# A change to a kernel

A Trainium2 kernel in raw Bass. Each change is traced through the code before it is run; then its result is given, and at the end why.

## The inputs

From the reference program:

~~~python
D_MODEL = 1024
BATCH = 1
SEQ = 1024
DEPTH = 2
D_MIX = D_MODEL
HEAD_DIM = 64
NSA_WIDTH = D_MIX // 2
CONV_WIDTH = D_MIX - NSA_WIDTH
N_HEADS = NSA_WIDTH // HEAD_DIM
N_KV = 2
GROUP = N_HEADS // N_KV
N_CONV_GROUPS = CONV_WIDTH // HEAD_DIM
KV_W = N_KV * HEAD_DIM
N_BRANCH = 3
ROT_DIM = HEAD_DIM // 4
ROPE_THETA = 500000.0
CMP_LEN = 32
CMP_STRIDE = 16
CMP_HIDDEN = 128
SEL_BLOCK = 64
N_SEL = 8
WINDOW = 512
Q_BLOCK = 64
CONV_K = 3
D_FF = 2816
EPS = 1e-6
N_IN = NSA_WIDTH + 6 * KV_W + N_HEADS * N_BRANCH + 3 * CONV_WIDTH
kernel_name = "hymba_nsa_shortconv_convffn_adaln"
_drawn_inputs = setup_inputs
def setup_inputs(seed: int = 0) -> dict:
    key = jax.random.key(seed)
    ks = jax.random.split(key, 24)
    f32 = jnp.float32
    def nrm(k, shape, scale):
        return jax.random.normal(k, shape, f32) * scale
    x = nrm(ks[0], (BATCH, SEQ, D_MODEL), 1.0)
    c = nrm(ks[1], (BATCH, D_MODEL), 1.0)
    offs = jax.random.randint(ks[2], (BATCH, 1), 0, 4096, dtype=jnp.int32)
    positions = (offs + jnp.arange(SEQ, dtype=jnp.int32)[None, :]).astype(jnp.int32)
    return {
        "x": x,
        "c": c,
        "positions": positions,
        "w_mod": nrm(ks[3], (DEPTH, D_MODEL, 6 * D_MODEL), 0.5 * D_MODEL ** -0.5),
        "b_mod": nrm(ks[4], (DEPTH, 6 * D_MODEL), 0.02),
        "norm1_g": 1.0 + nrm(ks[5], (DEPTH, D_MODEL), 0.02),
        "w_in": nrm(ks[6], (DEPTH, D_MODEL, N_IN), D_MODEL ** -0.5),
        "cmp_pe_k": nrm(ks[7], (DEPTH, CMP_LEN, HEAD_DIM), 0.1),
        "cmp_w1_k": nrm(ks[8], (DEPTH, CMP_LEN * HEAD_DIM, CMP_HIDDEN), (CMP_LEN * HEAD_DIM) ** -0.5),
        "cmp_w2_k": nrm(ks[9], (DEPTH, CMP_HIDDEN, HEAD_DIM), CMP_HIDDEN ** -0.5),
        "cmp_pe_v": nrm(ks[10], (DEPTH, CMP_LEN, HEAD_DIM), 0.1),
        "cmp_w1_v": nrm(ks[11], (DEPTH, CMP_LEN * HEAD_DIM, CMP_HIDDEN), (CMP_LEN * HEAD_DIM) ** -0.5),
        "cmp_w2_v": nrm(ks[12], (DEPTH, CMP_HIDDEN, HEAD_DIM), CMP_HIDDEN ** -0.5),
        "conv_w": nrm(ks[13], (DEPTH, CONV_K, CONV_WIDTH), CONV_K ** -0.5),
        "grp_g_attn": 1.0 + nrm(ks[14], (DEPTH, NSA_WIDTH), 0.02),
        "grp_g_conv": 1.0 + nrm(ks[15], (DEPTH, CONV_WIDTH), 0.02),
        "w_out": nrm(ks[16], (DEPTH, D_MIX, D_MODEL), D_MIX ** -0.5),
        "norm2_g": 1.0 + nrm(ks[17], (DEPTH, D_MODEL), 0.02),
        "ffn_up": nrm(ks[18], (DEPTH, D_MODEL, 2 * D_FF), D_MODEL ** -0.5),
        "ffn_conv": nrm(ks[19], (DEPTH, CONV_K, 2 * D_FF), CONV_K ** -0.5),
        "ffn_down": nrm(ks[20], (DEPTH, D_FF, D_MODEL), D_FF ** -0.5),
        "final_g": 1.0 + nrm(ks[21], (D_MODEL,), 0.02),
    }
def setup_inputs(seed=0):
    import zlib
    import numpy as np
    out = dict(_drawn_inputs(seed))
    spreads = {}
    factors = {'norm1_g': 4.631,
     'cmp_pe_k': 8.0,
     'grp_g_attn': 8.0,
     'grp_g_conv': 8.0,
     'norm2_g': 6.64,
     'final_g': 7.461,
     'cmp_pe_v': 2.969}
    for name, (base, spread) in spreads.items():
        noise = np.random.default_rng([zlib.crc32(name.encode()), seed]).standard_normal(out[name].shape)
        drawn = base * np.exp(spread * noise) if base else spread * noise
        out[name] = __import__('jax').numpy.asarray(drawn.astype(out[name].dtype))
    for name, factor in factors.items():
        out[name] = (out[name] * factor).astype(out[name].dtype)
    return out
~~~

## The kernel

This version passes the check below. Parts that the changes do not touch are left out, as marked.

~~~python
from contextlib import ExitStack
# ... lines 2 to 7 stand in the diff
ACT = mybir.ActivationFunctionType
AX = mybir.AxisListType.X
P = 128
D = 1024
KD = D // P
S = 1024
HS = 512
NT = S // P
DEPTH = 2
HD = 64
NH = 8
NKV = 2
# ... lines 20 to 26 stand in the diff
EPS = 1e-6
BIG = -1e30
SCALE = HD ** -0.5
ROUND = 1.5 * 2.0 ** 23
TWO_PI = 6.283185307179586
# ... lines 32 to 34 left out
NVG = 2 * P + 3 * NH
GATE = 2 * P
PB_MOD, P_N1, P_N2, P_GA, P_GC, P_CW, P_T2 = 0, 48, 56, 64, 68, 72, 84
P_T0, P_T1 = 128, 172
# ... lines 39 to 45 stand in the diff
GROUPS = 192
RING = 96
SQ_FIRST, SQ_LAYER = 8, 20
VEC_CONV = 88
VEC_LAYER = 440
class Chain:
    def __init__(self, eng, sem):
        self.eng, self.sem, self.base, self.k, self.stack = eng, sem, 0, 0, []
# ... lines 54 to 58 left out
    def enter(self, iv, per):
        self.stack.append((self.base, self.k, per))
        self.base, self.k = self.base + self.k + iv * per, 0
    def leave(self, n):
        base, k, per = self.stack.pop()
        assert self.k == per, f"{self.sem}: {self.k} increments in a body said to have {per}"
        self.base, self.k = base, k + n * per
# ... lines 66 to 83 left out
def build(nc, x, c, positions, w_mod, b_mod, norm1_g, w_in, cmp_pe_k, cmp_w1_k, cmp_w2_k, cmp_pe_v,
          cmp_w1_v, cmp_w2_v, conv_w, grp_g_attn, grp_g_conv, w_out, norm2_g, ffn_up, ffn_conv,
          ffn_down, final_g, k_f32, k_mask, out):
    with ExitStack() as ctx:
        def sb(name, shape, dt=F32):
            return ctx.enter_context(nc.sbuf_tensor(name, shape, dt))
        def sem(name):
# ... lines 91 to 96 stand in the diff
        kT = big[:, 4:7, :]
        vcT = big[:, 7, :]
        kvpe = big[:, 8:12, :]
        att = big[:, 8:12, :].rearrange("p a (b f) -> p (a b) f", b=2)
        mixc = big[:, 12:16, :]
        cc_s = big[:, 16, :]
        cprod = big[:, 17, :]
        probs = hT[:, 4:6, :]
        probsT = hT[:, 6, :].rearrange("p (r f) -> p r f", r=2)
# ... lines 106 to 115 stand in the diff
        sq = sb("sq", [P, 2, S])
        acc = sb("acc", [P, S])
        rt = sb("rt", [P, S])
        kf = sb("kf", [P, k_f32.shape[1]])
        kb = sb("kb", [P, k_mask.shape[1]], BF16)
        qs = sb("qs", [P, NC, P])
        prow = sb("prow", [P, 3, P])
        prm = sb("prm", [P, NPRM])
        mod = sb("mod", [P, 48])
        gsc = sb("gsc", [P, 2, KD])
# ... lines 126 to 173 left out
        w_in_sem = [sem(f"w_in{i}") for i in range(2)]
        half_done = [sem(f"half_done{i}") for i in range(2)]
        w_used = [sem(f"w_used{i}") for i in range(2)]
# ... lines 177 to 180 left out
        mod_done = sem("mod_done")
# ... lines 182 to 189 left out
        xn_ready = sem("xn_ready")
        h_ready = sem("h_ready")
# ... lines 192 to 231 left out
        att_normed = sem("att_normed")
        attT_done = sem("attT_done")
        attT_ready = sem("attT_ready")
        wo_added = sem("wo_added")
# ... lines 236 to 241 stand in the diff
        fin_turned = sem("fin_turned")
        fin_copied = [sem(f"fin_copied{i}") for i in range(2)]
        out_done = [sem(f"out_done{i}") for i in range(2)]
        mod_part = sem("mod_part")
# ... lines 246 to 248 left out
        block = ctx.enter_context(nc.Block())
        def apart(eng):
            eng.sem_inc(waited, 1)
        @block.sync
        def _(sp):
            def load_mod(l, m, n):
                for b in range(2):
                    sp.wait_ge(wm_used[b], n + 1)
                    sp.dma_start(wm[:, b, :, :], w_mod[l, b * HS:b * HS + HS, bass.ds(m * P, 2 * P)].rearrange(
                        "(k p) f -> p k f", p=P)).then_inc(wm_in[b], 16)
            def load_w(slot, n, w, l, col, row0=0, nk=KD):
                sp.wait_ge(w_used[slot], n + 1)
                src = w[l, row0:row0 + nk * P, bass.ds(col, P)].rearrange("(k p) f -> p k f", p=P)
                sp.dma_start(wr[:, slot, 0:4, :], src[:, 0:4, :]).then_inc(w_in_sem[slot], 16)
                sp.dma_start(wr[:, slot, 4:nk, :], src[:, 4:nk, :]).then_inc(w_in_sem[slot], 16)
            sp.dma_start(crow[0:8, :], c.rearrange("o (k f) -> (o k) f", f=P)).then_inc(const_in, 16)
            sp.dma_start(crow[8:16, :], final_g.rearrange("(k f) -> k f", f=P)).then_inc(const_in, 16)
            sp.dma_start(kf[:, :], k_f32).then_inc(const_in, 16)
# ... lines 267 to 275 left out
            with sp.Fori(0, DEPTH) as l:
# ... lines 277 to 292 left out
                ml, wl = l * M_LAYER + M_FIRST, l * W_LAYER
                with sp.Fori(0, 2) as t:
                    for s in range(2):
                        sp.wait_ge(w_used[s], wl + W_Q + t + 1)
                        for g in range(2):
                            sp.dma_start(wr[:, s, :, 64 * g:64 * g + 64],
                                         w_in[l, :, bass.ds((t * 2 + s) * HD + 256 * g, HD)].rearrange(
                                             "(k p) f -> p k f", p=P)).then_inc(w_in_sem[s], 16)
# ... lines 301 to 304 left out
                for n in range(8):
                    s, w1 = n % 2, (cmp_w1_k, cmp_w1_v)[n // 4]
                    sp.wait_ge(w_used[s], wl + W_C1 + n // 2 + 1)
                    for h in range(2):
                        sp.dma_start(wr[64 * h:64 * h + 64, s, :, :],
                                     w1[l, (n % 4) * 512:(n % 4) * 512 + 512, :].rearrange(
                                         "(t d) f -> d t f", d=HD)).then_inc(w_in_sem[s], 16)
                sp.dma_start(wv[:, :, 0:P], w_in[l, :, COL_VS:COL_VS + P].rearrange(
                    "(k p) f -> p k f", p=P)).then_inc(wv_in, 16)
                sp.dma_start(wv[:, :, P:NVG], w_in[l, :, COL_VW:COL_VW + NVG - P].rearrange(
                    "(k p) f -> p k f", p=P)).then_inc(wv_in, 16)
                with sp.Fori(0, 2) as t:
                    for n in range(6):
                        col = COL_CONV + (512, 1024, 0)[n % 3] + (n // 3) * P
                        load_w(n % 2, wl + t * 3 + (W_CV + n // 2), w_in, l, t * (2 * P) + col)
                        if n < 4:
                            load_mod(l, t * 8 + (32 + 2 * n), ml + t * 4 + (8 + n))
                with sp.Fori(0, 4) as t:
# ... lines 323 to 336 stand in the diff
                    sp.dma_start(out[0, bass.ds((t * 2 + s) * P, P), :], raw[:, s, :]).then_inc(out_done[s], 16)
            for s in range(2):
                sp.wait_ge(out_done[s], 16 * 4)
        @block.tensor
        def _(pe):
            for s in range(2):
                pe.sem_inc(w_used[s], 1)
            pe.sem_inc(prow_turned, 1)
            pe.sem_inc(mod_done, 1)
            pe.sem_inc(t_done, 1)
            pe.sem_inc(pv_done, 1)
            pe.sem_inc(cs_done, 1)
            def mod_pair(n, col0):
                pe.wait_ge(wm_used[1], n + 2)
                for s in range(2):
                    mm = pe.matmul(ps[:, 7, bass.ds(col0 + s, 1)], accm[:, s * P:s * P + P], ones[:, 0:1],
                                   start=True, stop=True)
                mm.then_inc(mod_done, 1)
            def gemm(slot, n, rhs, nk=KD, before=None, after=None):
                pe.wait_ge(w_in_sem[slot], (n + 1) * 32)
                for hf in range(2):
                    for k in range(nk):
                        if before is not None and hf == 0:
                            before(k)
                        mm = pe.matmul(ps[:, 2 * slot + hf, :], wr[:, slot, k, :],
                                       rhs(k)[:, hf * HS:hf * HS + HS], start=(k == 0), stop=(k == nk - 1))
                    mm.then_inc((half_done, w_used)[hf][slot], 1)
                    if after is not None:
                        after(hf)
            def sum_squares(n):
                pe.wait_ge(sq_added, n + 2)
                for hf in range(2):
                    mm = pe.matmul(ps[:, 4 + hf, :], ones, acc[:, hf * HS:hf * HS + HS], start=True, stop=True)
# ... lines 370 to 372 left out
            with pe.Fori(0, 4) as t:
                for s in range(2):
                    pe.wait_ge(x_in[s], t * 16 + 16)
                    pe.wait_ge(x_kept[s], t + 1)
                    for k in range(KD):
                        mm = pe.transpose(ps[:, 2 * s + k // 4, (k % 4) * P:(k % 4) * P + P],
# ... lines 379 to 382 left out
            def scores(l, i, c, j):
                g, window = j % 2, j // 2
                tiles = key_tiles(i, window)
                nk = len(tiles) * P
                lo, hi = 64 * g, 64 * g + 64
# ... lines 388 to 390 left out
                for b in range((nk + HS - 1) // HS):
# ... lines 392 to 404 left out
                    mm = pe.matmul(bank[:, 0:w], qs[lo:hi, 0, :],
# ... lines 406 to 408 left out
            def turn(l, i, c, j):
                tiles = key_tiles(i, j // 2)
                pe.wait_ge(p_ready, l * JOBS + c * 4 + (16 * i + j + 3))
                for group in range(n_groups(i)):
                    r, before = ring_of(i, j, group)
                    pe.wait_ge(pt_ready[r], l * RING + before(c) + 1)
                    for a in range(4 * group, min(4 * group + 4, len(tiles))):
                        mm = pe.transpose(ps[:, 4 + r, (a % 4) * P:(a % 4) * P + P],
                                          probs[:, j % 2, a * P:a * P + P], ident)
                    mm.then_inc(t_done, 1)
            def weigh(l, i, c, j):
# ... lines 420 to 422 left out
                for group in range(n_groups(i)):
                    r, before = ring_of(i, j, group)
                    pe.wait_ge(pt_ready[r], l * RING + before(c) + 2)
                    for a in range(4 * group, min(4 * group + 4, len(tiles))):
                        mm = pe.matmul(ps[:, 6 + window, bass.ds(c * HD + 256 * g, HD)],
# ... lines 428 to 431 left out
            with pe.Fori(0, DEPTH) as l:
                wl, ml = l * W_LAYER, l * M_LAYER + M_FIRST
# ... lines 434 to 476 left out
                for t in range(NT):
                    if t >= 4:
                        pe.wait_ge(v_copied, l * NT + (t - 3))
                    for k in range(KD):
                        mm = pe.matmul(ps[:, t % 4, 0:NVG], hT[:, k, t * P:t * P + P], wv[:, k, :],
# ... lines 482 to 485 left out
                for kv in range(2):
                    for g in range(2):
                        lhs, rhs = (w2[:, 0, :], hid[:, 0, g, :]) if kv == 0 else (hid[:, 1, g, :], w2[:, 1, :])
                        mm = pe.matmul(ps[64 * g:64 * g + 64, 4 + kv, 0:HD], lhs, rhs, start=True, stop=True)
# ... lines 490 to 493 left out
                with pe.Fori(0, 2) as t:
                    def compressed(p):
                        u, step = p // 3, p % 3
                        n = l * NT + t * 4 + u
                        if step == 0:
                            pe.wait_ge(qsc_ready, n + 1)
                            pe.wait_ge(oc_read, n + 1)
                            for cc in range(NC):
                                for g in range(2):
                                    mm = pe.matmul(ps[:, 4 + g, cc * HD:cc * HD + HD],
# ... lines 504 to 506 left out
                        elif step == 1:
                            pe.wait_ge(pc_ready, n + 1)
                            pe.wait_ge(selT_ready, n + 1)
                            for cc in range(NC):
                                mm = pe.transpose(ps[:, 6, cc * P:cc * P + P],
                                                  pc[:, cc, :, :].rearrange("p g n -> p (g n)"), ident)
                            mm.then_inc(pcT_done, 1)
                        else:
                            pe.wait_ge(pcT_ready, n + 1)
                            for cc in range(NC):
                                for g in range(2):
                                    mm = pe.matmul(ps[:, 4 + g, 256 + cc * HD:256 + cc * HD + HD],
# ... lines 519 to 525 left out
                    for n in range(6):
                        free, count = ((cv_prod, 1), (cv_out, 1), (cc_copied, 1), (cv_prod, 2),
# ... lines 528 to 554 left out
                for k in range(4):
# ... lines 556 to 558 left out
                    for i in range(NT):
                        if k == 0:
                            pe.wait_ge(att_normed, l * NT + (i + 1))
                        mm = pe.transpose(ps[:, 2 * s + i // 4, (i % 4) * P:(i % 4) * P + P],
                                          att[:, i, k * P:k * P + P], ident)
                    mm.then_inc(attT_done, 1)
                pe.wait_ge(attT_ready, l * 4 + 4)
                pe.wait_ge(mixc_ready, l * 4 + 4)
                apart(pe)
                with pe.Fori(0, 4) as t:
                    for s in range(2):
# ... lines 570 to 593 stand in the diff
                if t >= 2:
                    pe.wait_ge(fin_copied[s], t // 2)
                for k in range(KD):
                    if t == 0:
                        pe.wait_ge(fin_ready, k + 1)
                    mm = pe.transpose(ps[:, 2 * s + k // 4, (k % 4) * P:(k % 4) * P + P],
                                      hT[:, k, t * P:t * P + P], ident)
                mm.then_inc(fin_turned, 1)
        @block.scalar
        def _(act):
            act.sem_inc(x_kept[0], 1)
            act.sem_inc(pj_copied, 3)
            act.sem_inc(p_ready, 2)
            act.sem_inc(pt_ready[1], 1)
            def slot(s):
                return ps[:, 2 * s:2 * s + 2, :].rearrange("p b f -> p (b f)")
            def square(src, s, n, ready=None):
                if ready is not None:
                    act.wait_ge(*ready)
                act.wait_ge(sq_added, n + 1)
                apart(act)
                act.activation(sq[:, s, :], src, ACT.Square).then_inc(sq_ready, 1)
# ... lines 616 to 626 stand in the diff
                act.wait_ge(x_turned, t * 2 + 1)
                act.activation(xT[:, :, bass.ds(t * 2 * P, P)],
                               slot(0).rearrange("p (k f) -> p k f", f=P), ACT.Copy).then_inc(x_kept[0], 1)
            act.wait_ge(angle_ready, 2)
# ... lines 631 to 634 left out
            for k in range(KD):
                square(xT[:, k, :], k % 2, k)
            def softmax(l, i, c, j):
                g, window = j % 2, j // 2
                nk = len(key_tiles(i, window)) * P
# ... lines 640 to 644 left out
                act.activation(probs[:, g, 0:nk], slot(g)[:, 0:nk], ACT.Exp, bias=smax[:, g, 1:2], scale=SCALE,
                               accum_out=ssum[:, i % 2, window, bass.ds(c + 4 * g, 1)]).then_inc(p_ready, 1)
            def keep_turned(l, i, c, j):
                for group in range(n_groups(i)):
                    r, _ = ring_of(i, j, group)
                    if r == 1:
                        w = (min(4 * group + 4, len(key_tiles(i, j // 2))) - 4 * group) * P
                        after = groups_through(i, c, j) - n_groups(i) + group + 1
                        act.wait_ge(t_done, l * GROUPS + after + 1)
                        act.wait_ge(pv_done, l * JOBS + c * 4 + (16 * i + j + 1))
                        act.activation(probsT[:, 1, 0:w], ps[:, 5, 0:w], ACT.Copy).then_inc(pt_ready[1], 1)
# ... lines 656 to 674 stand in the diff
                                   scale=-1.0).then_inc(hid_exp, 1)
                    act.wait_ge(hid_ready, l * 2 + kv + 1)
                for t in range(NT):
                    act.wait_ge(v_done, l * NT + (t + 1))
                    act.activation(gate[:, t, :], ps[:, t % 4, GATE:NVG], ACT.Exp, scale=-1.0).then_inc(gate_exp, 1)
                    act.activation(vals[:, t, :], ps[:, t % 4, 0:GATE], ACT.Copy).then_inc(v_copied, 1)
                with act.Fori(0, 2) as t:
                    for p in range(12):
                        n, m = p // 2, p // 2 // 3
                        mm = l * 4 + t * 2 + m
                        if p % 2:
                            if n % 3 == 0:
                                act.wait_ge(w_used[n % 2], wl + t * 3 + (W_CV + n // 2 + 2))
                                act.wait_ge(cv_prod, mm + 1)
                                act.activation(cc_s, slot(n % 2), ACT.Copy).then_inc(cc_copied, 1)
                            elif n % 3 == 1:
                                act.wait_ge(cv_prod, mm + 2)
                                apart(act)
                                act.activation(mixc[:, bass.ds(t * 2 + m, 1), :].rearrange("p a f -> p (a f)"),
                                               cprod, ACT.Identity,
                                               scale=prm[:, bass.ds(t * 2 + (P_CW + 8 + m), 1)]).then_inc(cv_tap, 1)
# ... lines 696 to 729 left out
                for k in range(4):
                    act.wait_ge(attT_done, l * 4 + (k + 1))
                    act.activation(hT[:, k, :], slot(k % 2), ACT.Identity,
                                   scale=prm[:, P_GA + k:P_GA + k + 1]).then_inc(attT_ready, 1)
                with act.Fori(0, 4) as t:
                    for s in range(2):
# ... lines 736 to 758 stand in the diff
                if t >= 2:
                    act.wait_ge(out_done[0], 16 * (t // 2))
                act.activation(raw[:, 0, :], slot(0), ACT.Copy).then_inc(fin_copied[0], 1)
        @block.gpsimd
        def _(pool):
            pool.sem_inc(sq_added, 2)
# ... lines 765 to 773 stand in the diff
                    steps = [(w, w, cact[:, 2, 4 * b:4 * b + 4].unsqueeze(2).to_broadcast([P, 4, 2 * P]), ALU.mult),
                             (w[:, 0:2, :], w[:, 0:2, :], w[:, 2:4, :], ALU.add)]
                    if b == 0:
                        steps += [(accm[:, :], w[:, 0, :], w[:, 1, :], ALU.add)]
                    else:
                        steps += [(w[:, 0, :], w[:, 0, :], w[:, 1, :], ALU.add),
                                  (accm[:, :], accm[:, :], w[:, 0, :], ALU.add)]
                    for dst, in0, in1, op in steps[:-1]:
                        summed.inc(pool.tensor_tensor(dst, in0, in1, op))
                        summed.wait()
                    if b == 1:
                        pool.wait_ge(wm_used[0], n + 2)
                    dst, in0, in1, op = steps[-1]
                    ins = pool.tensor_tensor(dst, in0, in1, op)
                    ins.then_inc(wm_used[b], 1)
# ... lines 789 to 793 left out
            def add(s, n, zeros):
                pool.wait_ge(sq_ready, n + 1)
                pool.wait_ge(sq_added, n + 2)
                pool.wait_ge(acc_zero, zeros)
                pool.tensor_tensor(acc[:, :], acc[:, :], sq[:, s, :], ALU.add).then_inc(sq_added, 1)
# ... lines 799 to 806 left out
            with pool.Fori(0, DEPTH) as l:
                summed.enter(l, 5 * M_LAYER)
                sl, z, ml = l * SQ_LAYER + SQ_FIRST, l * 3, l * M_LAYER + M_FIRST
# ... lines 810 to 814 left out
                with pool.Fori(0, 2) as t:
                    summed.enter(t, 5 * 4)
                    for p in range(12):
                        if p % 3 == 0:
# ... lines 819 to 822 left out
                            pool.tensor_copy(qs[:, :, :], qT[:, :, bass.ds(u * P, P)]).then_inc(qsc_ready, 1)
# ... lines 824 to 829 left out
                apart(pool)
                with pool.Fori(0, NT) as i:
                    with pool.Fori(0, NC) as cc:
                        pool.wait_ge(s_done, l * JOBS + i * 16 + cc * 4 + 1)
                        pool.tensor_copy(qs[:, 0, :], qT[:, bass.ds(cc, 1), bass.ds(i * P, P)].rearrange(
                            "p a f -> p (a f)")).then_inc(qs_ready, 1)
                zero(z + 2)
                with pool.Fori(0, 4) as t:
# ... lines 838 to 849 stand in the diff
            dve.sem_inc(x_kept[1], 1)
            dve.sem_inc(rope_done, 1)
            dve.sem_inc(cv_prod, 1)
            dve.sem_inc(cv_out, 1)
            dve.sem_inc(oc_read, 1)
            dve.sem_inc(selT_ready, 1)
            dve.sem_inc(pt_ready[0], 1)
            dve.sem_inc(o_read, 1)
            dve.sem_inc(s_done, 1)
# ... lines 859 to 864 stand in the diff
                v.inc(ins)
                v.wait()
            def slot(s):
                return ps[:, 2 * s:2 * s + 2, :].rearrange("p b f -> p (b f)")
            def at(t3, k):
                return t3[:, bass.ds(k, 1), :].rearrange("p a f -> p (a f)")
            def inverse_rms(n, count):
                dve.wait_ge(ss_done, n + 1)
                dve.tensor_scalar(rt[:, :], ps[:, 4:6, :].rearrange("p b f -> p (b f)"), 1.0 / count, EPS,
                                  ALU.mult, ALU.add).then_inc(ms_ready, 1)
# ... lines 875 to 885 left out
            dve.tensor_tensor(cact[:, 2, :], cst[:, 0:8], cact[:, 0, :], ALU.mult).then_inc(cact_ready, 1)
            with dve.Fori(0, 4) as t:
                dve.wait_ge(x_turned, t * 2 + 2)
                dve.tensor_copy(xT[:, :, bass.ds((t * 2 + 1) * P, P)],
                                slot(1).rearrange("p (k f) -> p k f", f=P)).then_inc(x_kept[1], 1)
# ... lines 891 to 903 left out
            def row_max(l, i, c, j):
                g = j % 2
                nk = len(key_tiles(i, j // 2)) * P
# ... lines 907 to 909 left out
            def keep_turned(l, i, c, j):
                for group in range(n_groups(i)):
                    r, _ = ring_of(i, j, group)
# ... lines 913 to 938 left out
            with dve.Fori(0, DEPTH) as l:
                v.enter(l, VEC_LAYER)
                wl, ml = l * W_LAYER, l * M_LAYER + M_FIRST
# ... lines 942 to 1108 left out
                dve.tensor_scalar(ssq[:, 1, :], ssq[:, 0, :], 1.0 / 512, EPS, ALU.mult, ALU.add).then_inc(att_ms, 1)
                dve.wait_ge(att_rms, l + 1)
                own(dve.reciprocal(ssq[:, 0, :], ssq[:, 1, :]))
                for i in range(NT):
                    dve.tensor_scalar(att[:, i, :], att[:, i, :], ssq[:, 0, i:i + 1], None,
                                      ALU.mult).then_inc(att_normed, 1)
                with dve.Fori(0, 4) as t:
                    for s in range(2):
                        dve.wait_ge(w_used[s], wl + W_WO + t + 2)
                        xd = at(xT, t * 2 + s)
# ... lines 1119 to 1127 stand in the diff
                        for s in range(2):
                            dve.wait_ge(u_tap, l * (2 * NF) + t * 2 + (2 * f0 + s + 1))
                            for back, tap0 in ((1, P_T1), (2, P_T0)):
                                ins = dve.scalar_tensor_tensor(
                                    out=raw[:, s, back:S], in0=slot(s)[:, 0:S - back],
                                    scalar=prm[:, bass.ds(t + (tap0 + f0 + NF * s), 1)],
                                    in1=raw[:, s, back:S], op0=ALU.mult, op1=ALU.add)
                                if back == 1:
                                    own(ins)
# ... lines 1137 to 1152 stand in the diff
                dve.scalar_tensor_tensor(out=hT[:, k, :], in0=xT[:, k, :], scalar=cst[:, 8 + k:9 + k],
                                         in1=rt[:, :], op0=ALU.mult, op1=ALU.mult).then_inc(fin_ready, 1)
            for t in range(1, NT, 2):
                dve.wait_ge(fin_turned, t + 1)
                if t >= 2:
                    dve.wait_ge(out_done[1], 16 * (t // 2))
                dve.tensor_copy(raw[:, 1, :], slot(1)).then_inc(fin_copied[1], 1)
def shape_constants():
# ... lines 1161 to 1164 left out
    rope = np.zeros((P, P), f32)
# ... lines 1166 to 1211 left out
~~~

## The check

Each version is built for the chip and then run in the instruction-level simulator with its race detector on. The run must end, and the outputs must be finite and agree with the reference within bounds. A version can fail by a data race, a semaphore race, a deadlock, NaN or inf, wrong values, a read of memory that it has not written, or a refusal by the build. The simulator fills memory that was never written with NaN and refuses most reads of bytes that still belong to an earlier tile.

## Change 1, to the kernel above

~~~diff
--- before.py
+++ after.py
@@ -2,6 +2,7 @@
 import concourse.bass as bass
 from concourse import mybir
 F32 = mybir.dt.float32
+F32R = mybir.dt.float32r
 BF16 = mybir.dt.bfloat16
 I32 = mybir.dt.int32
 ALU = mybir.AluOpType
@@ -20,7 +21,7 @@
 NC = NH // NKV
 DFF = 2816
 NF = DFF // P
-ROUNDS = ((0, 8), (8, 7), (15, 7))
+ROUNDS = ((0, 4), (4, 4), (8, 4), (12, 4), (16, 3), (19, 3))
 NCMP = 63
 NBLK = 16
 NSEL = 8
@@ -39,7 +40,10 @@
 P_PEK, P_PEV = 216, 248
 NPRM = 280
 W_LAYER = 52
-W_Q, W_K, W_C1, W_CV, W_WO, W_UP = 0, 2, 4, 8, 14, (18, 30, 41)
+W_Q, W_K, W_C1, W_CV, W_WO, W_FF = 0, 2, 4, 8, 14, 18
+W_ROUND = tuple(sum(nf + 2 for _, nf in ROUNDS[:r]) for r in range(len(ROUNDS)))
+W_FFN = W_LAYER - W_FF
+ADDED = KD * len(ROUNDS)
 M_LAYER = 24
 M_FIRST = 8
 JOBS = NT * NC * 4
@@ -91,6 +95,16 @@
             return ctx.enter_context(nc.semaphore(name))
         ps = ctx.enter_context(nc.psum_tensor("ps", [P, 8, HS], F32))
         xT = sb("xT", [P, KD, S])
+        with ExitStack() as over:
+            def split(name, shape):
+                return over.enter_context(nc.sbuf_tensor(name, shape, F32R))
+            h_lo = split("h_lo", [P, KD, S])
+            y_hi = split("y_hi", [P, 4, S])
+            y_lo = split("y_lo", [P, 4, S])
+            h_hi = split("h_hi", [P, KD, S])
+            w_hi = split("w_hi", [P, 2, S])
+            split("tables", [P, 2, S])
+            w_lo = split("w_lo", [P, 2, S])
         hT = sb("hT", [P, KD, S])
         big = sb("big", [P, 20, S])
         qT = big[:, 0:4, :]
@@ -106,10 +120,9 @@
         wv = big[:, 15:18, :].rearrange("p a f -> p (a f)")[:, 0:KD * NVG].rearrange(
             "p (k f) -> p k f", k=KD)
         vals = big[:, 6:8, :].rearrange("p a (b f) -> p (a b) f", f=2 * P)
-        ycat = big[:, 0:8, :]
         cosT, sinT = big[:, 18, :], big[:, 19, :]
+        wr = sb("wr", [P, 2, KD, P])
         gate = sb("gate", [P, NT, 3 * NH])
-        wr = sb("wr", [P, 2, KD, P])
         wm = sb("wm", [P, 2, KD // 2, 2 * P])
         accm = sb("accm", [P, 2 * P])
         raw = sb("raw", [P, 2, S])
@@ -236,6 +249,12 @@
         u_tap = sem("u_tap")
         u_ready = sem("u_ready")
         silu_ready = sem("silu_ready")
+        w_high = [sem(f"w_high{i}") for i in range(2)]
+        w_split = [sem(f"w_split{i}") for i in range(2)]
+        h_high = sem("h_high")
+        prod_ready = sem("prod_ready")
+        y_high = sem("y_high")
+        dn_done = sem("dn_done")
         y_ready = sem("y_ready")
         dn_added = sem("dn_added")
         fin_ready = sem("fin_ready")
@@ -323,14 +342,20 @@
                     for s in range(2):
                         load_w(s, wl + W_WO + t, w_out, l, (t * 2 + s) * P)
                 for r, (f0, nf) in enumerate(ROUNDS):
+                    w0 = wl + W_FF + W_ROUND[r]
                     with sp.Fori(0, nf) as t:
                         for s in range(2):
-                            load_w(s, wl + W_UP[r] + t, ffn_up, l, t * P + (f0 * P + s * DFF))
-                    with sp.Fori(0, 4) as t:
+                            load_w(s, w0 + t, ffn_up, l, t * P + (f0 * P + s * DFF))
+                        if r < 2:
+                            load_mod(l * -1 + 1, t * 2 + 8 * r, ml + 16 + 4 * r + t)
+                    with sp.Fori(0, 2) as t:
                         for s in range(2):
-                            load_w(s, wl + W_UP[r] + nf + t, ffn_down, l, (t * 2 + s) * P, f0 * P, nf)
-                            if r == len(ROUNDS) - 1:
-                                load_mod(l * -1 + 1, t * 4 + 2 * s, ml + 16 + t * 2 + s)
+                            sp.wait_ge(w_used[s], w0 + nf + t + 1)
+                            src = ffn_down[l, f0 * P:f0 * P + nf * P, bass.ds((t * 2 + s) * (2 * P), 2 * P)].rearrange(
+                                "(k p) f -> p k f", p=P)
+                            dst = wr[:, s, :, :].rearrange("p (k b) f -> p k (b f)", b=2)
+                            sp.dma_start(dst[:, 0:2, :], src[:, 0:2, :]).then_inc(w_in_sem[s], 16)
+                            sp.dma_start(dst[:, 2:nf, :], src[:, 2:nf, :]).then_inc(w_in_sem[s], 16)
             with sp.Fori(0, 4) as t:
                 for s in range(2):
                     sp.wait_ge(fin_copied[s], t + 1)
@@ -570,24 +595,61 @@
                         pe.wait_ge(wo_added, l * 8 + t * 2 + (s + 1))
                         gemm(s, wl + W_WO + t, lambda k: hT[:, k, :] if k < 4 else mixc[:, k - 4, :])
                 sum_squares(l * SQ_LAYER + SQ_FIRST + 12)
+                def three(out, w, k, cols, hi, lo, first, last):
+                    for m, (a, b) in enumerate(((w_hi, hi), (w_hi, lo), (w_lo, hi))):
+                        mm = pe.matmul(out, a[:, w, k:k + P], b[:, cols], start=first and m == 0,
+                                       stop=last and m == 2)
+                    return mm
+                def up(r, t, pair):
+                    f0, nf = ROUNDS[r]
+                    for s in range(2):
+                        pe.wait_ge(w_split[s], l * W_FFN + t + (W_ROUND[r] + 1))
+                        pe.wait_ge(u_ready, l * (2 * NF) + t * 2 + (2 * f0 + s + 1))
+                        if s == 1 and r > 0:
+                            pe.wait_ge(dn_added, l * ADDED + (KD * r + 2))
+                        for hf in range(2):
+                            cols = slice(hf * HS, hf * HS + HS)
+                            for k in range(KD):
+                                if s == 0 and hf == 0 and r == 0 and isinstance(t, int):
+                                    pe.wait_ge(h_ready, l * 16 + (8 + k + 1))
+                                mm = three(ps[:, 2 * s + hf, :], s, k * P, cols, h_hi[:, k, :], h_lo[:, k, :],
+                                           k == 0, k == KD - 1)
+                            if hf == 1:
+                                mm.then_inc(w_used[s], 1)
+                            elif s == 0 and pair is not None:
+                                mod_pair(ml + 16 + pair, pair * 2)
+                def down(r, t, s):
+                    f0, nf = ROUNDS[r]
+                    first = isinstance(t, int) and t == 0 and s == 0
+                    pe.wait_ge(w_split[s], l * W_FFN + t + (W_ROUND[r] + nf + 1))
+                    groups = [(k, b) for ks in (range(nf - 1), (nf - 1,)) for b in range(2) for k in ks]
+                    for k, b in groups:
+                        if k == 0:
+                            if first:
+                                pe.wait_ge(u_ready, l * (2 * NF) + (2 * (f0 + nf) + b + 1))
+                            else:
+                                pe.wait_ge(dn_added, l * ADDED + t * 4 + (KD * r + 2 * s + b + 1))
+                        if first and k == nf - 1 and b == 0:
+                            pe.wait_ge(y_ready, l * NF + (f0 + nf + 1))
+                        for hf in range(2):
+                            mm = three(ps[:, 2 * b + hf, :], s, (2 * k + b) * P, slice(hf * HS, hf * HS + HS),
+                                       y_hi[:, k, :], y_lo[:, k, :], k == 0, k == nf - 1)
+                        if k == nf - 1:
+                            mm.then_inc((dn_done, w_used[s])[b], 1)
                 for r, (f0, nf) in enumerate(ROUNDS):
-                    pe.wait_ge(dn_added, l * 24 + (8 * r + 2))
+                    pe.wait_ge(dn_added, l * ADDED + (KD * r + (1 if r else 2)))
                     apart(pe)
-                    with pe.Fori(0, nf) as t:
+                    if r == 0 or r == 2:
+                        up(r, 0, 7 if r == 2 else None)
+                        with pe.Fori(1, nf) as t:
+                            up(r, t, t - 1 if r == 0 else None)
+                    else:
+                        with pe.Fori(0, nf) as t:
+                            up(r, t, t + 3 if r == 1 else None)
+                    pe.wait_ge(y_ready, l * NF + (f0 + nf))
+                    for t in range(2):
                         for s in range(2):
-                            pe.wait_ge(u_ready, l * (2 * NF) + t * 2 + (2 * f0 + s + 1))
-                            gemm(s, wl + W_UP[r] + t, lambda k: hT[:, k, :],
-                                 before=(lambda k: pe.wait_ge(h_ready, l * 16 + (8 + k + 1)))
-                                 if s == 0 and r == 0 else None)
-                    pe.wait_ge(u_ready, l * (2 * NF) + (2 * (f0 + nf) + 2))
-                    pe.wait_ge(y_ready, l * NF + (f0 + nf + 1))
-                    apart(pe)
-                    with pe.Fori(0, 4) as t:
-                        for s in range(2):
-                            pe.wait_ge(dn_added, l * 24 + t * 2 + (8 * r + s + 1))
-                            gemm(s, wl + W_UP[r] + nf + t, lambda k: ycat[:, k, :], nk=nf)
-                            if r == len(ROUNDS) - 1:
-                                mod_pair(ml + 16 + t * 2 + s, t * 4 + 2 * s)
+                            down(r, t, s)
             sum_squares(DEPTH * SQ_LAYER + SQ_FIRST)
             for t in range(NT):
                 s = t % 2
@@ -616,11 +678,11 @@
             def root(n):
                 act.wait_ge(ms_ready, n + 1)
                 act.activation(rt[:, :], rt[:, :], ACT.Sqrt).then_inc(rms_ready, 1)
-            def shift(n, mod0):
+            def shift(n, mod0, dst, done):
                 for k in range(KD):
                     act.wait_ge(xn_ready, n + (k + 1))
-                    act.activation(hT[:, k, :], hT[:, k, :], ACT.Identity,
-                                   bias=mod[:, mod0 + k:mod0 + k + 1]).then_inc(h_ready, 1)
+                    act.activation(dst[:, k, :], hT[:, k, :], ACT.Identity,
+                                   bias=mod[:, mod0 + k:mod0 + k + 1]).then_inc(done, 1)
             act.wait_ge(cst_ready, 1)
             act.activation(cact[:, 0, :], cst[:, 0:8], ACT.Exp, scale=-1.0).then_inc(c_exp, 1)
             with act.Fori(0, 4) as t:
@@ -656,19 +718,22 @@
             with act.Fori(0, DEPTH) as l:
                 wl, sl = l * W_LAYER, l * SQ_LAYER + SQ_FIRST
                 root(l * 3)
-                shift(l * 16, 0)
+                shift(l * 16, 0, hT, h_ready)
                 def copy_chunk(s, n, chunk, dst, rope):
                     for hf in range(2):
-                        act.wait_ge((half_done, w_used)[hf][s], n + 1 + hf)
+                        if hf == 0:
+                            act.wait_ge(half_done[s], l * W_FF + n + 1)
+                        else:
+                            act.wait_ge(w_used[s], wl + n + 2)
                         if rope is not None and hf == 0:
                             act.wait_ge(rope_done, l * 14 + rope * 2 + 1)
                         act.activation(dst[:, hf * HS:hf * HS + HS], ps[:, 2 * s + hf, :],
                                        ACT.Copy).then_inc(pj_copied, 1)
                 with act.Fori(0, 2) as t:
                     for s in range(2):
-                        copy_chunk(s, wl + W_Q + t, t * 2 + s, raw[:, s, :], t * 2 + s - 1 if s else t * 2)
+                        copy_chunk(s, t + W_Q, t * 2 + s, raw[:, s, :], t * 2 + s - 1 if s else t * 2)
                 for n, rope in enumerate((4, None, 5, 6)):
-                    copy_chunk(n % 2, wl + W_K + n // 2, 4 + n, vcT if n == 1 else raw[:, n % 2, :], rope)
+                    copy_chunk(n % 2, W_K + n // 2, 4 + n, vcT if n == 1 else raw[:, n % 2, :], rope)
                 for kv in range(2):
                     act.wait_ge(w_used[1], wl + W_C1 + 2 * kv + 2 + 1)
                     act.activation(hidt[:, :, 0:NCMP], ps[:, 2 * kv:2 * kv + 2, 0:NCMP], ACT.Exp,
@@ -736,23 +801,46 @@
                         square(xT[:, bass.ds(t * 2 + s, 1), :].rearrange("p a f -> p (a f)"), s,
                                sl + 4 + t * 2 + s, (wo_added, l * 8 + t * 2 + (s + 3)))
                 root(l * 3 + 2)
-                shift(l * 16 + 8, 24)
+                def high_weights(s, n, width=S):
+                    act.wait_ge(w_in_sem[s], (wl + W_FF + n + 1) * 32)
+                    apart(act)
+                    act.activation(w_hi[:, s, 0:width], wr[:, s, :, :].rearrange("p k f -> p (k f)")[:, 0:width],
+                                   ACT.Copy).then_inc(w_high[s], 1)
+                for s in range(2):
+                    high_weights(s, 0)
+                shift(l * 16 + 8, 24, h_hi, h_high)
                 act.wait_ge(sq_added, sl + 12 + 2)
                 for r, (f0, nf) in enumerate(ROUNDS):
-                    with act.Fori(0, nf) as t:
+                    last = r == len(ROUNDS) - 1
+                    w0 = W_ROUND[r]
+                    def up(t, width):
                         for s in range(2):
                             if s == 0:
-                                act.wait_ge(y_ready, l * NF + t + (f0 + 1))
-                            act.wait_ge(w_used[s], wl + W_UP[r] + t + 2)
+                                act.wait_ge(prod_ready, l * NF + t + (f0 + 1))
+                            act.wait_ge(w_used[s], wl + t + (W_FF + w0 + 2))
                             apart(act)
                             act.activation(raw[:, s, :], slot(s), ACT.Identity,
                                            scale=prm[:, bass.ds(t + (P_T2 + f0 + NF * s), 1)]).then_inc(u_tap, 1)
+                            high_weights(s, t + (w0 + 1), width)
                         act.wait_ge(u_ready, l * (2 * NF) + t * 2 + (2 * f0 + 1 + 2))
+                        act.wait_ge(y_ready, l * NF + t + (f0 + 1))
+                        apart(act)
                         act.activation(sq[:, 0, :], raw[:, 0, :], ACT.Silu).then_inc(silu_ready, 1)
-                with act.Fori(0, 4) as t:
-                    for s in range(2):
-                        square(xT[:, bass.ds(t * 2 + s, 1), :].rearrange("p a f -> p (a f)"), s,
-                               sl + 12 + t * 2 + s, (dn_added, l * 24 + t * 2 + (16 + s + 3)))
+                        act.wait_ge(prod_ready, l * NF + t + (f0 + 2))
+                        apart(act)
+                        act.activation(y_hi[:, bass.ds(t, 1), :].rearrange("p a f -> p (a f)"), sq[:, 0, :],
+                                       ACT.Copy).then_inc(y_high, 1)
+                    with act.Fori(0, nf - 1) as t:
+                        up(t, S)
+                    up(nf - 1, nf * 2 * P)
+                    for t in range(2):
+                        for s in range(2):
+                            if not (last and t == 1):
+                                high_weights(s, w0 + nf + t + 1, S if t else nf * 2 * P)
+                            if last:
+                                for b in range(2):
+                                    m = 4 * t + 2 * s + b
+                                    square(xT[:, m, :], b, sl + 12 + m, (dn_added, l * ADDED + (KD * r + m + 3)))
             root(DEPTH * 3)
             for t in range(0, NT, 2):
                 act.wait_ge(fin_turned, t + 1)
@@ -765,9 +853,10 @@
             for b in range(2):
                 pool.sem_inc(wm_used[b], 1)
             summed = Chain(pool, mod_part)
-            def mod_products(n):
-                pool.wait_ge(mod_done, n + 1)
-                for b in range(2):
+            def mod_products(n, halves=(0, 1)):
+                if 0 in halves:
+                    pool.wait_ge(mod_done, n + 1)
+                for b in halves:
                     pool.wait_ge(wm_in[b], n * 16 + 16)
                     apart(pool)
                     w = wm[:, b, :, :]
@@ -838,12 +927,38 @@
                     for s in range(2):
                         add(s, sl + 4 + t * 2 + s, z + 3)
                 zero(z + 3)
-                with pool.Fori(0, 4) as t:
-                    summed.enter(t, 10)
-                    for s in range(2):
-                        mod_products(ml + 16 + t * 2 + s)
-                        add(s, sl + 12 + t * 2 + s, z + 4)
-                    summed.leave(4)
+                def low(out, whole, high, ready, count, done):
+                    pool.wait_ge(ready, count)
+                    apart(pool)
+                    pool.tensor_tensor(out, whole, high, ALU.subtract).then_inc(done, 1)
+                def low_weights(s, n, width=S):
+                    low(w_lo[:, s, 0:width], wr[:, s, :, :].rearrange("p k f -> p (k f)")[:, 0:width],
+                        w_hi[:, s, 0:width],
+                        w_high[s], l * W_FFN + n + 1, w_split[s])
+                for s in range(2):
+                    low_weights(s, 0)
+                for r, (f0, nf) in enumerate(ROUNDS):
+                    last = r == len(ROUNDS) - 1
+                    def up(t, width):
+                        for s in range(2):
+                            if r < 2:
+                                mod_products(ml + 16 + 4 * r + t, (s,))
+                            low_weights(s, t + (W_ROUND[r] + 1), width)
+                        low(y_lo[:, bass.ds(t, 1), :].rearrange("p a f -> p (a f)"), sq[:, 0, :],
+                            y_hi[:, bass.ds(t, 1), :].rearrange("p a f -> p (a f)"),
+                            y_high, l * NF + t + (f0 + 1), y_ready)
+                    with pool.Fori(0, nf - 1) as t:
+                        summed.enter(t, 5 if r < 2 else 0)
+                        up(t, S)
+                        summed.leave(nf - 1)
+                    up(nf - 1, nf * 2 * P)
+                    for t in range(2):
+                        for s in range(2):
+                            if not (last and t == 1):
+                                low_weights(s, W_ROUND[r] + nf + t + 1, S if t else nf * 2 * P)
+                            if last:
+                                for b in range(2):
+                                    add(b, sl + 12 + 4 * t + 2 * s + b, z + 4)
                 summed.leave(DEPTH)
         @block.vector
         def _(dve):
@@ -859,6 +974,7 @@
             dve.sem_inc(wo_added, 2)
             dve.sem_inc(u_ready, 2)
             dve.sem_inc(y_ready, 1)
+            dve.sem_inc(prod_ready, 1)
             dve.sem_inc(dn_added, 2)
             v = Chain(dve, vec)
             def own(ins):
@@ -1119,9 +1235,17 @@
                         dve.scalar_tensor_tensor(out=xd, in0=slot(s), scalar=mod[:, bass.ds(t * 2 + (16 + s), 1)],
                                                  in1=xd, op0=ALU.mult, op1=ALU.add).then_inc(wo_added, 1)
                 inverse_rms(l * 3 + 2, D)
+                def low_input(k):
+                    dve.wait_ge(h_high, l * KD + k + 1)
+                    dve.wait_ge(xn_ready, l * 16 + (8 + k + 1))
+                    dve.scalar_tensor_tensor(out=h_lo[:, k, :], in0=hT[:, k, :], scalar=mod[:, 24 + k:25 + k],
+                                             in1=h_hi[:, k, :], op0=ALU.add, op1=ALU.subtract).then_inc(h_ready, 1)
                 for k in range(KD):
                     dve.scalar_tensor_tensor(out=hT[:, k, :], in0=xT[:, k, :], scalar=gsc[:, 1, k:k + 1],
                                              in1=rt[:, :], op0=ALU.mult, op1=ALU.mult).then_inc(xn_ready, 1)
+                    if k:
+                        low_input(k - 1)
+                low_input(KD - 1)
                 for r, (f0, nf) in enumerate(ROUNDS):
                     with dve.Fori(0, nf) as t:
                         v.enter(t, 2)
@@ -1137,16 +1261,20 @@
                             ins.then_inc(u_ready, 1)
                         dve.wait_ge(silu_ready, l * NF + t + (f0 + 1))
                         dve.wait_ge(u_ready, l * (2 * NF) + t * 2 + (2 * f0 + 2 + 2))
-                        dve.tensor_tensor(at(ycat, t), sq[:, 0, :], raw[:, 1, :], ALU.mult).then_inc(y_ready, 1)
+                        dve.tensor_tensor(sq[:, 0, :], sq[:, 0, :], raw[:, 1, :], ALU.mult).then_inc(prod_ready, 1)
                         v.leave(nf)
-                    with dve.Fori(0, 4) as t:
+                    with dve.Fori(0, 2) as t:
                         for s in range(2):
-                            dve.wait_ge(w_used[s], wl + W_UP[r] + nf + t + 2)
-                            dve.wait_ge(dn_added, l * 24 + (8 * r + 2))
-                            xd = at(xT, t * 2 + s)
-                            dve.scalar_tensor_tensor(out=xd, in0=slot(s),
-                                                     scalar=mod[:, bass.ds(t * 2 + (40 + s), 1)],
-                                                     in1=xd, op0=ALU.mult, op1=ALU.add).then_inc(dn_added, 1)
+                            for b in range(2):
+                                if b == 0:
+                                    dve.wait_ge(dn_done, l * (ADDED // 2) + t * 2 + (KD // 2 * r + s + 1))
+                                else:
+                                    dve.wait_ge(w_used[s], wl + t + (W_FF + W_ROUND[r] + nf + 2))
+                                dve.wait_ge(dn_added, l * ADDED + (KD * r + 2))
+                                xd = at(xT, t * 4 + (2 * s + b))
+                                dve.scalar_tensor_tensor(out=xd, in0=slot(b),
+                                                         scalar=mod[:, bass.ds(t * 4 + (40 + 2 * s + b), 1)],
+                                                         in1=xd, op0=ALU.mult, op1=ALU.add).then_inc(dn_added, 1)
                 v.leave(DEPTH)
             inverse_rms(DEPTH * 3, D)
             for k in range(KD):
~~~

### Trace

1. The hunks, in order.
   - Constants: `F32R`; six ROUNDS of 4,4,4,4,3,3; `W_FF`=18; `W_ROUND`=(0,6,12,18,24,29); `W_FFN`=34; `ADDED`=48.
   - Memory: a closed stack holds h_lo, y_hi, y_lo, h_hi, w_hi, tables, w_lo. wr moves to directly behind big, and ycat goes.
   - Eight new semaphores.
   - SP: new FFN loads, with `load_mod` moved into rounds 0 and 1.
   - PE: `three`, `up`, `down` on banks 0-3, `mod_pair` on bank 7.
   - ACT: `shift` takes dst; `copy_chunk` waits half_done by 18 per layer; `high_weights`, y_hi.
   - Pool: `mod_products` in halves; w_lo and y_lo; adds.
   - DVE: prod_ready; `low_input` into h_lo; adds read slot(b).

2. What lies over what? In KiB past xT: h_lo 0-32, y_hi 32-48, y_lo 48-64, h_hi 64-96, w_hi 96-104, tables 104-112, w_lo 112-120. With stack allocation, hT then takes 0-32, big 32-112, wr 112-120. So h_lo is hT, y_hi big[0:4], y_lo big[4:8], h_hi big[8:16], w_hi big[16:18], w_lo wr. cosT and sinT sit at big[18:20], under `tables`, which nobody writes. The final footprint does not grow.

3. In-place splits. Pool computes `w_lo = wr - w_hi` over the same bytes, element by element, after w_high. ACT's read of wr is complete by then. DVE computes h_lo over hT after h_high, so ACT's read of hT is complete. Its own hT write is waited for with `xn_ready`, l*16+8+k+1. Could `low_input(k-1)` wait for something not yet issued? It is issued after chunk k's xn, so the count can be met.

4. Do the new buffers clobber live data? h_hi covers att and mixc. `shift` waits xn_ready, which follows ss_done, and the sum of squares follows every wo add and hence every W_WO gemm. `high_weights(s, 0)` waits w_in_sem (wl+19)*32, and that load waited for the last W_WO gemm; cc_s and cprod were consumed to form mixc before it. In the next layer, wv (big[15:18]) loads after SP waits `w_used` for the C1 stage, so PE has finished with h_hi and w_hi.

5. Weight counts. Per slot a layer has 18+22+12 = 52 chunks. Each FFN load adds 32 to w_in_sem. w_used starts at 1, so the load of chunk n waits n+1. w_high per slot: 1 for chunk 0, 22 from ups, 12-1 from downs, in total 34 = W_FFN. Pool's calls match these one for one. The next round's chunk 0 gets width S (`S if t else`), and downs get nf*2*P (1024 or 768), which is exactly what the DMA filled. No unwritten column is read.

6. half_done: the FFN no longer increments it. The old waits at l*52+n+1 matched 52 per layer, of which 22+12 = 34 were FFN gemms, leaving 18 = W_FF. `copy_chunk` uses l*18+n+1, while w_used keeps wl+n+2. Any other half_done wait would be in omitted lines; none is printed.

7. PE `up`, with u_ready starting at 2. At trip 0 the waits are 2f0+1 and 2f0+2. At trip 2 of round 0, s=1 the wait is 6, reached after trip 1's second increment. The last trip follows the same formula. At round entry r>0, dn_added 8r+1 means m=6 has been added from slot 0. s=1 waits 8r+2, meaning m=7 from slot 1. Round 0 waits l*48+2. h_ready is awaited only at r=0, t=0, s=0, hf=0, which covers all k before any other use.

8. PE `down`. Chunk m = 4t+2s+b matches the column block (2t+s)*256+128b and `(2*k + b) * P`. For nf=4 the order is k=0..2 in b=0, k=0..2 in b=1, then k=3 in each. These are four different banks, so a start in one does not clear the others, given the Trainium skill's PSUM page, where a first matmul clears only its own bank. y_ready starts at 1: the wait f0+nf covers y[0..nf-2], and f0+nf+1 guards the last. Slot reuse waits 8r+m+1, i.e. m-2 added. dn_done gets 4 per round, 24 per layer = ADDED//2. DVE reads banks 0-1 while PE ends in 2-3, so the two do not meet.

9. sq[:,0,:] now has Silu, the in-place product, the y_hi copy and the y_lo subtract. Could the next Silu overwrite it before Pool reads? ACT waits `y_ready` f0+t+1, which is Pool's trip t-1. The y_hi copy waits prod_ready f0+t+2, this trip's product. raw[:,0,:] is guarded by prod_ready f0+t+1. In the last round `square` rewrites sq only after dn_added, behind a down that waited for the final y_ready. y_hi in round r+1 is written after w_used of that round's first up, and the Trainium skill's TensorE page says matmuls end in program order, so the former downs are done.

10. Modulation, base ml+16. SP loads n=0..3 in round 0 and 4..7 in round 1. Pool splits halves b=0 and b=1 around low_weights. PE runs pairs 0..2 at round 0 trips 1..3, pairs 3..6 in round 1, pair 7 at round 2 trip 0. Deadlock? Pool trip t, half 0, needs mod_done for pair t-1, at PE trip t, s=0, hf=0. PE needs w_split[0] for chunk t and wm_used[1] for pair t-1, both from Pool trip t-1. Across the boundary, Pool round 1 trip 0 needs pair 3, at PE round 1 trip 0. Its weights are split at Pool's t=1, s=0 step before that round. No cycle. SP's load_mod n waits wm_used n+1, Pool's previous product.

11. `summed`: half 0 gives 2 increments and half 1 gives 3, so a trip is 5. Round: 3*5 through leave(nf-1), then 5 more, so two rounds give 40, the old 4*10. Later rounds enter with 0 and leave with 0, and the assert holds.

12. Could SP block ACT? `high_weights(0, t+1)` needs SP's load at trip t+1, which waits PE chunk t of slot 0 and the earlier load_mod, itself fed by Pool trip t-1. ACT has passed w_used[0] for chunk t by then. In the last round, ACT and Pool both interleave the split with two squares or adds in the same order, and the squares need dn_added for that pair and, through `sq_added`, Pool's add of the square two before.

13. h_ready is now raised by ACT for the first eight and DVE for the second eight. Every DVE increment follows h_high, hence ACT's first eight, and the next layer's ACT increments follow xn_ready from DVE. The phases do not mix.

14. Precision and legality. Both matmul operands are F32R written as F32R, 128x128 against 512 columns, into fp32 PSUM. hi·hi + hi·lo + lo·hi drops only lo·lo, so accuracy stays near fp32 provided the F32R write rounds as the matmul does. The Trainium skill does not give that rounding. GpSimd operands are all in SBUF.

15. Weighing: every printed count closes. The riskiest new access is Pool writing w_lo over wr; it is closed by the w_high wait before it and by w_used before the next DMA. Residual risk lies in F32R behaviour, the released overlay handles and unseen half_done waits. The forecast is a pass.

Verdict before the run: it passes the check (chance of passing: 83 in 100).

### Result

The version passed the check.

## Why change 1 passed

A near version read memory that it had not written, or went out of bounds:

~~~text
RuntimeError: Attempt to read data for sbuf tensor wr (id: 16) accessed memory that's potentially conflicting with
  - w_lo (line 100, 
~~~

From that version to this one (the hunks that bear on the fault; 2 others are left out):

~~~diff
--- before.py
+++ after.py
@@ -799,8 +802,8 @@
                                sl + 4 + t * 2 + s, (wo_added, l * 8 + t * 2 + (s + 3)))
                 root(l * 3 + 2)
-                def high_weights(s, n):
+                def high_weights(s, n, width=S):
                     act.wait_ge(w_in_sem[s], (wl + W_FF + n + 1) * 32)
                     apart(act)
-                    act.activation(w_hi[:, s, :], wr[:, s, :, :].rearrange("p k f -> p (k f)"),
+                    act.activation(w_hi[:, s, 0:width], wr[:, s, :, :].rearrange("p k f -> p (k f)")[:, 0:width],
                                    ACT.Copy).then_inc(w_high[s], 1)
                 for s in range(2):
@@ -811,5 +814,5 @@
                     last = r == len(ROUNDS) - 1
                     w0 = W_ROUND[r]
-                    with act.Fori(0, nf) as t:
+                    def up(t, width):
                         for s in range(2):
                             if s == 0:
@@ -819,5 +822,5 @@
                             act.activation(raw[:, s, :], slot(s), ACT.Identity,
                                            scale=prm[:, bass.ds(t + (P_T2 + f0 + NF * s), 1)]).then_inc(u_tap, 1)
-                            high_weights(s, t + (w0 + 1))
+                            high_weights(s, t + (w0 + 1), width)
                         act.wait_ge(u_ready, l * (2 * NF) + t * 2 + (2 * f0 + 1 + 2))
                         act.wait_ge(y_ready, l * NF + t + (f0 + 1))
@@ -828,8 +831,11 @@
                         act.activation(y_hi[:, bass.ds(t, 1), :].rearrange("p a f -> p (a f)"), sq[:, 0, :],
                                        ACT.Copy).then_inc(y_high, 1)
+                    with act.Fori(0, nf - 1) as t:
+                        up(t, S)
+                    up(nf - 1, nf * 2 * P)
                     for t in range(2):
                         for s in range(2):
                             if not (last and t == 1):
-                                high_weights(s, w0 + nf + t + 1)
+                                high_weights(s, w0 + nf + t + 1, S if t else nf * 2 * P)
                             if last:
                                 for b in range(2):
@@ -926,6 +932,7 @@
                     apart(pool)
                     pool.tensor_tensor(out, whole, high, ALU.subtract).then_inc(done, 1)
-                def low_weights(s, n):
-                    low(w_lo[:, s, :], wr[:, s, :, :].rearrange("p k f -> p (k f)"), w_hi[:, s, :],
+                def low_weights(s, n, width=S):
+                    low(w_lo[:, s, 0:width], wr[:, s, :, :].rearrange("p k f -> p (k f)")[:, 0:width],
+                        w_hi[:, s, 0:width],
                         w_high[s], l * W_FFN + n + 1, w_split[s])
                 for s in range(2):
@@ -933,20 +940,21 @@
                 for r, (f0, nf) in enumerate(ROUNDS):
                     last = r == len(ROUNDS) - 1
-                    with pool.Fori(0, nf) as t:
-                        if r < 2:
-                            summed.enter(t, 5)
+                    def up(t, width):
                         for s in range(2):
                             if r < 2:
                                 mod_products(ml + 16 + 4 * r + t, (s,))
-                            low_weights(s, t + (W_ROUND[r] + 1))
+                            low_weights(s, t + (W_ROUND[r] + 1), width)
                         low(y_lo[:, bass.ds(t, 1), :].rearrange("p a f -> p (a f)"), sq[:, 0, :],
                             y_hi[:, bass.ds(t, 1), :].rearrange("p a f -> p (a f)"),
                             y_high, l * NF + t + (f0 + 1), y_ready)
-                        if r < 2:
-                            summed.leave(nf)
+                    with pool.Fori(0, nf - 1) as t:
+                        summed.enter(t, 5 if r < 2 else 0)
+                        up(t, S)
+                        summed.leave(nf - 1)
+                    up(nf - 1, nf * 2 * P)
                     for t in range(2):
                         for s in range(2):
                             if not (last and t == 1):
-                                low_weights(s, W_ROUND[r] + nf + t + 1)
+                                low_weights(s, W_ROUND[r] + nf + t + 1, S if t else nf * 2 * P)
                             if last:
                                 for b in range(2):
~~~

The fragile place is the in-place split. `w_lo` is allocated over the bytes of `wr`, and Pool writes the low part where the raw weights stood. A read of `wr` is therefore good only where the next DMA has refilled the bytes.

For a down chunk SP loads only `dst[:, 0:2, :]` and `dst[:, 2:nf, :]`, each k being 256 columns. With nf=4 that is 1024, the whole slot. In the last two rounds nf=3 fills 768, so columns 768 to 1023 still hold `w_lo` of the preceding up chunk.

The near version split all S columns whatever the chunk. Its message names exactly this: a read of `wr` conflicting with `w_lo`. Likely it is ACT's read in `high_weights` for the first down chunk of the round `(16, 3)`.

The passing lines cut the width to `nf * 2 * P`. `up(nf - 1, nf * 2 * P)` peels the last trip, because that trip splits the first down chunk. `S if t else nf * 2 * P` covers the second down chunk, then the next round's up chunk at full width. Pool has the same widths.

The deciding rule is the checker's: it refuses most reads of bytes that still belong to another tensor, the read of `wr` in its message among them. In the near version the extra columns feed no matmul, since `(2*k + b) * P` ends at 768 for nf=3. Its effect on a chip was not run.

The trace in hindsight. The forecast was right. Step 5 decided it, with step 2 placing `w_lo` on `wr`: widths 1024 or 768, "exactly what the DMA filled". Recounted, the splits are 1+22+11 = 34 per slot and layer. Step 5 did not say that the unfilled 256 columns would hold stale `w_lo`, though steps 2 and 3 supply that. The simulator pass settles two doubts of step 15, the released overlay handles and unseen `half_done` waits. It also settles step 14's accuracy within the check's bounds. Step 6 leaned on left-out lines, and step 14 on a guess about F32R rounding, which the pass does not settle for the chip.

To carry over. When a split result is written over its own source buffer and some loads fill only part of a slot, compare each read's width with the columns that the latest DMA filled, including the loop trip that prefetches the first short chunk.
